# Longer load lead and restaged weight, operand and gate fetches in the seven-product retention projection

A Trainium2 kernel in Tile, reviewed for correctness before it was run.

## The reference

~~~python
import math
import jax, jax.numpy as jnp
from jax import lax
import numpy as np
D_MODEL = 1024
BATCH = 1
SEQ = 1024
DEPTH = 1
GRID_W = 64
CTX_LEN = 256
NA_HEADS = 8
NA_HEAD_DIM = 64
NA_WIN_H = 8
NA_WIN_W = 16
RET_HEADS = 4
RET_QK_DIM = 128
RET_V_DIM = 256
RET_CHUNK = 128
D_FF = int(math.ceil(8 * D_MODEL / 3 / 128)) * 128
CONV_W = 3
ROPE_BASE = 10000.0
EPS = 1e-6
NA_W = NA_HEADS * NA_HEAD_DIM
RET_QK_W = RET_HEADS * RET_QK_DIM
RET_V_W = RET_HEADS * RET_V_DIM
IN_SPLITS = [NA_W, NA_W, NA_W, RET_QK_W, RET_QK_W, RET_V_W, RET_V_W, D_MODEL, D_MODEL]
IN_COLS = sum(IN_SPLITS)
IN_OFFSETS = [int(o) for o in np.cumsum(IN_SPLITS)[:-1]]
kernel_name = "hybrid_natten_retention_convffn_dit"
def _rmsnorm(x, g):
    xf = x.astype(jnp.float32)
    y = xf * lax.rsqrt(jnp.mean(xf * xf, axis=-1, keepdims=True) + EPS)
    return y.astype(x.dtype) * g
def _modulate(h, shift, scale):
    return h * (1.0 + scale) + shift
def _heads(t, n_heads):
    b, n, _ = t.shape
    return t.reshape(b, n, n_heads, -1).transpose(0, 2, 1, 3)
def _merge_heads(t):
    b, h, n, d = t.shape
    return t.transpose(0, 2, 1, 3).reshape(b, n, h * d)
def _rope_axis(t, pos):
    nf = t.shape[-1] // 2
    inv = ROPE_BASE ** (-jnp.arange(nf, dtype=jnp.float32) / nf)
    ang = pos.astype(jnp.float32)[:, None] * inv[None, :]
    cos = jnp.cos(ang).astype(t.dtype)
    sin = jnp.sin(ang).astype(t.dtype)
    t1, t2 = t[..., :nf], t[..., nf:]
    return jnp.concatenate([t1 * cos - t2 * sin, t1 * sin + t2 * cos], axis=-1)
def _rope2d(t, rows, cols):
    half = t.shape[-1] // 2
    return jnp.concatenate([_rope_axis(t[..., :half], rows), _rope_axis(t[..., half:], cols)], axis=-1)
def _na_latent(q, k, v, kc, vc, rpb):
    b, h, n_rows, w, hd = q.shape
    kh = min(NA_WIN_H, n_rows)
    kw = NA_WIN_W
    cols = np.arange(w)
    c_start = np.clip(cols - kw // 2, 0, w - kw)
    cidx = c_start[:, None] + np.arange(kw)[None, :]
    dc = cidx - cols[:, None] + (NA_WIN_W - 1)
    qs = q * (hd ** -0.5)
    def row_block(r):
        r_start = jnp.clip(r - kh // 2, 0, n_rows - kh)
        kb = lax.dynamic_slice_in_dim(k, r_start, kh, axis=2)
        vb = lax.dynamic_slice_in_dim(v, r_start, kh, axis=2)
        k_win = kb[:, :, :, cidx]
        v_win = vb[:, :, :, cidx]
        q_row = lax.dynamic_index_in_dim(qs, r, axis=2, keepdims=False)
        dr = r_start + jnp.arange(kh) - r + (NA_WIN_H - 1)
        bias = rpb[:, dr[None, :, None], dc[:, None, :]]
        s_loc = jnp.einsum('bhqd,bhiqjd->bhqij', q_row, k_win) + bias[None]
        s_loc = s_loc.reshape(b, h, w, kh * kw)
        s_ctx = jnp.einsum('bhqd,bhcd->bhqc', q_row, kc)
        p = jax.nn.softmax(jnp.concatenate([s_loc, s_ctx], axis=-1).astype(jnp.float32), axis=-1).astype(v.dtype)
        p_loc = p[..., :kh * kw].reshape(b, h, w, kh, kw)
        p_ctx = p[..., kh * kw:]
        return (jnp.einsum('bhqij,bhiqjd->bhqd', p_loc, v_win)
                + jnp.einsum('bhqc,bhcd->bhqd', p_ctx, vc))
    out = lax.map(row_block, jnp.arange(n_rows))
    return out.transpose(1, 2, 0, 3, 4)
def _na_context(qc, kc, vc):
    s = jnp.einsum('bhqd,bhkd->bhqk', qc * (qc.shape[-1] ** -0.5), kc)
    p = jax.nn.softmax(s.astype(jnp.float32), axis=-1).astype(vc.dtype)
    return jnp.einsum('bhqk,bhkd->bhqd', p, vc)
def _ret_scan(q, k, v, log_g, s0, strict):
    b, h, n, dk = q.shape
    dv = v.shape[-1]
    L = RET_CHUNK
    nc = n // L
    lg = log_g.astype(jnp.float32)
    pos = jnp.arange(L, dtype=jnp.float32)
    diff = pos[:, None] - pos[None, :]
    keep = (diff > 0) if strict else (diff >= 0)
    dmat = jnp.where(keep[None], jnp.exp(lg[:, None, None] * jnp.maximum(diff, 0.0)[None]), 0.0).astype(q.dtype)
    xi = jnp.exp(lg[:, None] * (pos + 1.0)[None]).astype(q.dtype)[None, :, :, None]
    zeta = jnp.exp(lg[:, None] * (L - 1.0 - pos)[None]).astype(q.dtype)[None, :, :, None]
    g_chunk = jnp.exp(lg * L).astype(q.dtype)[None, :, None, None]
    def to_chunks(t):
        return t.reshape(b, h, nc, L, t.shape[-1]).transpose(2, 0, 1, 3, 4)
    def step(state, qkv):
        qc, kc, vc = qkv
        scores = jnp.einsum('bhld,bhmd->bhlm', qc, kc) * dmat
        out = (jnp.einsum('bhlm,bhmv->bhlv', scores, vc)
               + jnp.einsum('bhld,bhdv->bhlv', qc, state) * xi)
        state = g_chunk * state + jnp.einsum('bhmd,bhmv->bhdv', kc * zeta, vc)
        return state, out
    s_fin, outs = lax.scan(step, s0, (to_chunks(q), to_chunks(k), to_chunks(v)))
    return outs.transpose(1, 2, 0, 3, 4).reshape(b, h, n, dv), s_fin
def _bi_retention(q, k, v, lg_f, lg_b, s_f, s_b):
    o_f, sf = _ret_scan(q, k, v, lg_f, s_f, False)
    o_b, sb = _ret_scan(jnp.flip(q, 2), jnp.flip(k, 2), jnp.flip(v, 2), lg_b, s_b, True)
    return o_f + jnp.flip(o_b, 2), sf, sb
def _ret_output(o, g):
    of = o.astype(jnp.float32)
    mu = jnp.mean(of, axis=-1, keepdims=True)
    var = jnp.mean(jnp.square(of - mu), axis=-1, keepdims=True)
    on = ((of - mu) * lax.rsqrt(var + EPS)).astype(o.dtype)
    return _merge_heads(on) * jax.nn.silu(g)
def _merge(o_na, o_ret, gate_na, gate_ret, w_proj_na, w_proj_ret, w_out):
    merged = jax.nn.sigmoid(gate_na) * (o_na @ w_proj_na) + jax.nn.sigmoid(gate_ret) * (o_ret @ w_proj_ret)
    return merged @ w_out
def _conv_ffn(h, w_up, conv_w, conv_b, w_down):
    u = h @ w_up
    n = u.shape[1]
    pad = CONV_W // 2
    up = jnp.pad(u, ((0, 0), (pad, pad), (0, 0)))
    u = sum(up[:, i:i + n] * conv_w[i] for i in range(CONV_W)) + conv_b
    a, val = jnp.split(u, 2, axis=-1)
    return (jax.nn.silu(a) * val) @ w_down
def setup_inputs(seed: int = 0) -> dict:
    key = jax.random.key(seed)
    ks = jax.random.split(key, 20)
    def nrm(k, shape, s):
        return jax.random.normal(k, shape, jnp.float32) * s
    base_decay = jnp.asarray(np.log(1.0 - 2.0 ** (-5.0 - np.arange(RET_HEADS))), jnp.float32)
    return {
        "x": nrm(ks[0], (BATCH, SEQ, D_MODEL), 1.0),
        "c": nrm(ks[1], (BATCH, D_MODEL), 1.0),
        "ctx": nrm(ks[2], (BATCH, CTX_LEN, D_MODEL), 1.0),
        "c_ctx": nrm(ks[3], (D_MODEL,), 1.0),
        "w_ada": nrm(ks[4], (DEPTH, D_MODEL, 6 * D_MODEL), 0.5 * D_MODEL ** -0.5),
        "b_ada": nrm(ks[5], (DEPTH, 6 * D_MODEL), 0.01),
        "norm1_g": 1.0 + nrm(ks[6], (DEPTH, D_MODEL), 0.01),
        "w_in": nrm(ks[7], (DEPTH, D_MODEL, IN_COLS), D_MODEL ** -0.5),
        "na_rpb": nrm(ks[8], (DEPTH, NA_HEADS, 2 * NA_WIN_H - 1, 2 * NA_WIN_W - 1), 0.1),
        "ret_log_decay_fwd": base_decay[None] * (1.0 + nrm(ks[9], (DEPTH, RET_HEADS), 0.05)),
        "ret_log_decay_bwd": base_decay[None] * (1.0 + nrm(ks[10], (DEPTH, RET_HEADS), 0.05)),
        "w_proj_na": nrm(ks[11], (DEPTH, NA_W, D_MODEL), NA_W ** -0.5),
        "w_proj_ret": nrm(ks[12], (DEPTH, RET_V_W, D_MODEL), RET_V_W ** -0.5),
        "w_out": nrm(ks[13], (DEPTH, D_MODEL, D_MODEL), D_MODEL ** -0.5),
        "norm2_g": 1.0 + nrm(ks[14], (DEPTH, D_MODEL), 0.01),
        "w_up": nrm(ks[15], (DEPTH, D_MODEL, 2 * D_FF), D_MODEL ** -0.5),
        "conv_w": nrm(ks[16], (DEPTH, CONV_W, 2 * D_FF), CONV_W ** -0.5),
        "conv_b": nrm(ks[17], (DEPTH, 2 * D_FF), 0.01),
        "w_down": nrm(ks[18], (DEPTH, D_FF, D_MODEL), D_FF ** -0.5),
        "final_norm_g": 1.0 + nrm(ks[19], (D_MODEL,), 0.01),
    }
def reference(x, c, ctx, c_ctx, w_ada, b_ada, norm1_g, w_in, na_rpb, ret_log_decay_fwd,
              ret_log_decay_bwd, w_proj_na, w_proj_ret, w_out, norm2_g, w_up, conv_w, conv_b,
              w_down, final_norm_g):
    b, n, _ = x.shape
    n_rows = n // GRID_W
    t = jnp.arange(n)
    rows = t // GRID_W
    cols = t % GRID_W
    c_silu = jax.nn.silu(c)[:, None, :]
    cctx_silu = jax.nn.silu(c_ctx)[None, :]
    for l in range(DEPTH):
        last = l == DEPTH - 1
        sh1, sc1, g1, sh2, sc2, g2 = jnp.split(c_silu @ w_ada[l] + b_ada[l], 6, axis=-1)
        csh1, csc1, cg1, csh2, csc2, cg2 = jnp.split(cctx_silu @ w_ada[l] + b_ada[l], 6, axis=-1)
        hx = _modulate(_rmsnorm(x, norm1_g[l]), sh1, sc1)
        hc = _modulate(_rmsnorm(ctx, norm1_g[l]), csh1, csc1)
        (xq, xk, xv, xrq, xrk, xrv, xrg, xga, xgb) = jnp.split(hx @ w_in[l], IN_OFFSETS, axis=-1)
        (cq, ck, cv, crq, crk, crv, crg, cga, cgb) = jnp.split(hc @ w_in[l], IN_OFFSETS, axis=-1)
        kc_na, vc_na = _heads(ck, NA_HEADS), _heads(cv, NA_HEADS)
        grid = lambda tt: _heads(tt, NA_HEADS).reshape(b, NA_HEADS, n_rows, GRID_W, NA_HEAD_DIM)
        o_na = _na_latent(grid(xq), grid(xk), grid(xv), kc_na, vc_na, na_rpb[l])
        o_na = _merge_heads(o_na.reshape(b, NA_HEADS, n, NA_HEAD_DIM))
        rk_scale = RET_QK_DIM ** -0.5
        qc_r, kc_r, vc_r = _heads(crq, RET_HEADS), _heads(crk, RET_HEADS) * rk_scale, _heads(crv, RET_HEADS)
        s_zero = jnp.zeros((b, RET_HEADS, RET_QK_DIM, RET_V_DIM), x.dtype)
        o_ret_c, s_f, s_b = _bi_retention(qc_r, kc_r, vc_r, ret_log_decay_fwd[l], ret_log_decay_bwd[l], s_zero, s_zero)
        q_r = _rope2d(_heads(xrq, RET_HEADS), rows, cols)
        k_r = _rope2d(_heads(xrk, RET_HEADS), rows, cols) * rk_scale
        o_ret_x, _, _ = _bi_retention(q_r, k_r, _heads(xrv, RET_HEADS), ret_log_decay_fwd[l], ret_log_decay_bwd[l], s_f, s_b)
        o_ret = _ret_output(o_ret_x, xrg)
        x = x + g1 * _merge(o_na, o_ret, xga, xgb, w_proj_na[l], w_proj_ret[l], w_out[l])
        hx2 = _modulate(_rmsnorm(x, norm2_g[l]), sh2, sc2)
        x = x + g2 * _conv_ffn(hx2, w_up[l], conv_w[l], conv_b[l], w_down[l])
        if not last:
            o_na_c = _merge_heads(_na_context(_heads(cq, NA_HEADS), kc_na, vc_na))
            o_ret_c = _ret_output(o_ret_c, crg)
            ctx = ctx + cg1 * _merge(o_na_c, o_ret_c, cga, cgb, w_proj_na[l], w_proj_ret[l], w_out[l])
            hc2 = _modulate(_rmsnorm(ctx, norm2_g[l]), csh2, csc2)
            ctx = ctx + cg2 * _conv_ffn(hc2, w_up[l], conv_w[l], conv_b[l], w_down[l])
    return _rmsnorm(x, final_norm_g)
_drawn_inputs = setup_inputs
def setup_inputs(seed=0):
    import zlib
    import numpy as np
    out = dict(_drawn_inputs(seed))
    spreads = {}
    factors = {'b_ada': 5.403,
     'norm1_g': 8.0,
     'na_rpb': 8.0,
     'norm2_g': 8.0,
     'conv_b': 8.0,
     'final_norm_g': 5.673}
    for name, (base, spread) in spreads.items():
        noise = np.random.default_rng([zlib.crc32(name.encode()), seed]).standard_normal(out[name].shape)
        drawn = base * np.exp(spread * noise) if base else spread * noise
        out[name] = __import__('jax').numpy.asarray(drawn.astype(out[name].dtype))
    for name, factor in factors.items():
        out[name] = (out[name] * factor).astype(out[name].dtype)
    return out
~~~

## The kernel before

This version passed the check below.

Parts that the change does not touch are left out, as marked.

~~~python
from contextlib import nullcontext
import concourse.bass as bass
import concourse.tile as tile
from concourse import mybir
from concourse._compat import with_exitstack
from concourse.masks import make_identity
F32 = mybir.dt.float32
F32R = mybir.dt.float32r
AF = mybir.ActivationFunctionType
ALU = mybir.AluOpType
AX = mybir.AxisListType
PSUM = bass.MemoryType.PSUM
DRAM = bass.MemoryType.DRAM
P = 128
D = 1024
KB = D // P
T = 1024
NTB = T // P
C = 256
NCB = C // P
GW = 64
GR = T // GW
NJ = 8
NA_HEADS = 8
HD = 64
NPAIR = NA_HEADS // 2
RH = 4
DV = 256
FF = 2816
NF = FF // P
NPE = KB // 2
EPS = 1e-6
RKS = 128.0 ** -0.5
NEG = -1.0e30
@with_exitstack
def tile_hybrid_layer(ctx, tc: tile.TileContext, io, dbg=None):
    nc = tc.nc
    vec, act, pool, pe, sync = nc.vector, nc.scalar, nc.gpsimd, nc.tensor, nc.sync
    def sb(name, side, bufs=1):
        return tc.alloc_tile_pool(name=name, bufs=bufs, side=side, reuse_waits="tile")
    def ps(name, side, bufs=1):
        return tc.alloc_tile_pool(name=name, bufs=bufs, side=side, space=PSUM, reuse_waits="tile")
    dram = tc.alloc_tile_pool(name="dram", bufs=1, space=DRAM)
    d_ona = dram.tile([NPAIR, P, T], F32, name="d_ona")
    d_on = dram.tile([2, 2, NPAIR, P, 512], F32, name="d_on")
    d_b = dram.tile([KB, 2, P, 512], F32, name="d_b")
    d_r = dram.tile([2, NPAIR, 2, 512], F32, name="d_r")
    d_oret = dram.tile([RH * 2, P, T], F32, name="d_oret")
    d_x1 = dram.tile([T, D], F32, name="d_x1")
    d_ada = dram.tile([32, P], F32, name="d_ada")
    d_s = dram.tile([8, 4, P, 512], F32, name="d_s")
    d_g = dram.tile([RH + KB, 4, P, 512], F32, name="d_g")
    d_gate = dram.tile([2 * KB, 2, P, 512], F32, name="d_gate")
    d_pn = dram.tile([KB, 2, P, 512], F32, name="d_pn")
    d_orr = dram.tile([RH * 2, P, T], F32, name="d_orr")
    d_a = dram.tile([7, NF // 2, P, 512], F32, name="d_a")
    d_h = dram.tile([NTB // 2, P, KB, P], F32, name="d_h")
    d_t = dram.tile([4, NTB // 2, P, KB // 2, P], F32, name="d_t")
    d_w = dram.tile([NF // 2, 4, P, 512], F32, name="d_w")
    d_p = dram.tile([KB // 2, 4, P, 512], F32, name="d_p")
    d_rt = dram.tile([2, KB // 2, P, 512], F32, name="d_rt")
    cpool = sb("const", "left")
    edge = sb("edge", "right")
    tick = cpool.tile([P, 16], F32, name="pad")[:, 0:1]
    ex = cpool.tile([P, 5], F32, name="ex")
    edge.tile([P, 24], F32, name="pad")
    def const(name, shape):
        t = cpool.tile(shape, F32, name=name)
        sync.dma_start(t, io[name])
        return t
    ident = cpool.tile([P, P], F32, name="ident")
    make_identity(nc, ident)
    mhalf = cpool.tile([P, NTB + NCB], F32, name="mhalf")
    pool.memset(mhalf, -0.5)
    col = cpool.tile([P, 48], F32, name="col")
    rcol = cpool.tile([P, NPAIR, 2, NJ], F32, name="rcol")
    wpool = sb("wstream", "left")
    def split(hi, lo, src, lo_eng=None):
        act.copy(hi, src)
        (lo_eng or vec).tensor_tensor(lo, src, hi.bitcast(F32), ALU.subtract)
    def rawload(src, pin=lambda ins: ins):
        raw = wpool.tile([P, 512], F32, tag="raw", bufs=3, name="raw")
        pin(sync.dma_start(raw, src))
        return raw
    def wtile():
        return wpool.tile([P, 2, 512], F32R, tag="wc", bufs=6, name="wc")
# ... lines 87 to 115 left out
    hc = [hcpool.tile([P, KB, C], F32R, name="hc0"), {}]
# ... lines 117 to 120 left out
    def hxs(which, half):
        return lambda k: hxp(which, k, half * 512, 512)
    def hcs(which):
        return lambda k: hcp(which, k, 0, C)
    csp = sb("cs", "right")
    s0 = sb("start", "right")
    p0 = ps("start_ps", "right")
    ssq = cpool.tile([P, NTB + NCB], F32, name="ssq")
    rstd = cpool.tile([P, NTB + NCB], F32, name="rstd")
    xs, xT = {}, {}
    def s_tile(tag, bufs, n=D):
        return s0.tile([P, n], F32, tag=tag, bufs=bufs, name=tag)
# ... lines 133 to 143 left out
    def low(grid, half, kb, dt):
        p, n = (hxpool, 512) if grid else (hcpool, C)
        return p.tile([P, n], dt, tag=f"low{half}{kb}", name="low")
    for kb in (*range(KB // 2, KB), *range(KB // 2)):
        for half in range(2):
            hx[0][kb, half] = hxpool.tile([P, 512], F32R, tag=f"high{half}{kb}", name="hx0")
# ... lines 150 to 152 left out
    def p_tile(tag):
        return p0.tile([P, 512], F32, tag=tag, bufs=2 if tag == "tp" else 3, name=tag)
# ... lines 155 to 160 left out
    def transp(tb, kbs, tags=None, idle=0):
        grid, half, i = tb < NTB, tb // 4 % 2 if tb < NTB else 0, tb % 4 if tb < NTB else tb - NTB
        for n, kb in enumerate(kbs):
            if i == 0 and (grid or kb % 2 == 0):
                tps[grid, half, kb] = p_tile(tags[n])
                if not grid:
# ... lines 167 to 191 left out
    ccin = s0.tile([P, KB, 2], F32, name="ccin")
    ccol = s0.tile([P, KB, 32], F32, name="ccol")
    vec.memset(ccol, 0.0)
    cs2 = csp.tile([P, D], F32, name="cs")
# ... lines 196 to 205 left out
    GROUPS = [[kb] for kb in range(4)] + [[4, 5], [6, 7]]
    QS = [2 * len(kbs) for kbs in GROUPS]
    sel, sel4 = s0.tile([P, 4], F32, name="sel"), s0.tile([P, 2], F32, name="sel4")
# ... lines 209 to 223 left out
    def ag_ev(g, eng):
        arow_s[g] = s0.tile([P, 256], F32, tag="arow", bufs=1, name="arow")
# ... lines 226 to 240 left out
    acol = cpool.tile([P, 2, KB, 2], F32, name="acol")
# ... lines 242 to 264 left out
    def mm_tile():
        return pmm.tile([P, 512], F32, tag="mm", bufs=2, name="mm")
# ... lines 267 to 273 left out
    def gate_fill(p, tag, bufs, g, wg):
        db, br = g
        for half in range(2):
            m = mm_tile()
            yield from chain(m, wg, hxs(0, half), hxs(1, half), STEP)
            t = p.tile([P, 512], F32, tag=tag, bufs=bufs, name="gs")
# ... lines 280 to 284 left out
    STEP = 3
    NA_FILL = 5
    RET_FILL = 3
    NK = T + C
# ... lines 289 to 295 left out
    def place_lows():
        for i in range(2):
            kls.append([na.tile([P, NK], F32R, name=f"kL{i}{h}") for h in range(2)])
# ... lines 299 to 301 left out
    class Pair:
        def __init__(self, pr):
            self.pr = pr
            self.qS = [na.tile([P, T], F32R, tag=f"qS{h}", bufs=2, name=f"qS{h}") for h in range(2)]
            self.kH = [na.tile([P, NK], F32R, tag=f"kH{h}", bufs=2, name=f"kH{h}") for h in range(2)]
            self.kL = kls[pr % 2]
            self.vT = na.tile([P, NK], F32, tag="vT", bufs=1, name="vT")
# ... lines 309 to 347 left out
        def values(self):
            self.V = na.tile([P, NJ + NCB, 2, 2, HD], F32R, tag="V", bufs=1, name="V")
            for g0, n in ((0, 4), (4, 4), (8, 2)):
                tp = pna.tile([P, 4, 2, HD], F32, tag="pt", bufs=2, name="vtp")
# ... lines 352 to 356 left out
        def load_bias(self):
            self.bias = []
            for h in range(2):
                t = na.tile([P, 896], F32, tag="bias", bufs=2, name="bias")
                sync.dma_start(t, io["na_bias"][self.pr * 2 + h])
                self.bias.append(t)
    class Unit:
# ... lines 364 to 370 left out
        def scores(self):
            j, nl, nt, k0, pair = self.j, self.nl, self.nt, self.g0 * P, self.pair
            boff = 0 if j == 0 else (640 if j == NJ - 1 else 256)
            sl = [pna.tile([P, 512], F32, tag="sl", bufs=2, name="sl") for _ in range(2)]
            sc = pna.tile([P, 2, 512], F32, tag="sc", bufs=1, name="sc")[:, :, :C]
            self.st = st = na.tile([P, 16], F32, tag="st", bufs=3, name="st")
            self.Pm = Pm = [na.tile([P, 640], F32, tag="P", bufs=2, name="P") for _ in range(2)]
# ... lines 378 to 394 left out
        def transp(self, part):
            if part == 0:
                self.PT = [na.tile([P, 5, 2, P], F32R, tag="PT", bufs=2, name="PT") for _ in range(2)]
                for h in range(2):
                    tp = pna.tile([P, 4, P], F32, tag="pt", bufs=2, name="ptp")
                    for c in range(4):
                        pe.transpose(tp[:, c], self.Pm[h][:, c * P : (c + 1) * P], ident)
                    PT = self.PT[h]
                    act.copy(PT[:, 0:4, 0], tp)
                    vec.tensor_tensor(PT[:, 0:4, 1], tp, PT[:, 0:4, 0].bitcast(F32), ALU.subtract)
            elif self.nch == 5:
                tp = pna.tile([P, 4, P], F32, tag="pt", bufs=2, name="ptp")
                for h in range(2):
                    pe.transpose(tp[:, h], self.Pm[h][:, 4 * P : 5 * P], ident)
                for h in range(2):
                    PT = self.PT[h]
                    act.copy(PT[:, 4, 0], tp[:, h])
                    vec.tensor_tensor(PT[:, 4, 1], tp[:, h], PT[:, 4, 0].bitcast(F32), ALU.subtract)
        def values(self):
            R = pna.tile([P, 2, 2 * P], F32, tag="pt", bufs=2, name="R")
# ... lines 415 to 418 left out
            self.rs = rs = na.tile([P, 2, P], F32, tag="rs", bufs=2, name="rs")
# ... lines 420 to 429 left out
    def ada_load():
        w = na.tile([P, D], F32, tag="aw", bufs=2, name="aw")
# ... lines 432 to 440 left out
    KH = KB // 2
    NH, EARLY, PRE = NF // 2, 4, 4
# ... lines 443 to 475 left out
    dec = cpool.tile([P, RH, 6], F32, name="dec")
# ... lines 477 to 513 left out
    def ctx_mm(t):
        m = mt[0, t, 2] = pna.tile([P, 512], F32, tag="pt", bufs=2, name="cm")
        mm_a(m[:, :C], first[t], hcs(0), hcs(1))
    ch = {}
    with tc.manual_schedule():
# ... lines 519 to 826 left out
        ):
            na.tile(shape, dt, tag=tag, bufs=bufs, name=tag)
        place = na.tile([P, NJ + NCB, 2, 2, HD], F32R, tag="V", bufs=1, name="place").rearrange("p g h i d -> p (g h i d)")
# ... lines 830 to 915 left out
    na.tile([P, 2, P], F32, tag="rs", bufs=2, name="rs")
# ... lines 917 to 952 left out
    rt_ps = pna.tile([P, 512], F32, tag="pt", bufs=2, name="rtp")
    pe.transpose(rt_ps[: 2 * NPAIR * NJ, :P], rcol.rearrange("p a h j -> p (a h j)"), ident)
    rrow = na.tile([P, 2, P], F32, tag="rs", bufs=2, name="rrow")
# ... lines 956 to 963 left out
    cosT = rc.tile([P, NTB + 1, 2, 32], F32, name="rope")
    sync.dma_start(cosT, io["rope"])
    Dm = rc.tile([P, RH, P], F32, name="Dm")
    def decay_masks():
        dtab = rt.tile([P, 4, P], F32, tag="nrm", bufs=2, name="dtab")
        sync.dma_start(dtab, io["dtab"])
        for h in range(RH):
            f, b = lg[:, 0, h : h + 1], lg[:, 1, h : h + 1]
            e1 = rt.tile([P, 2, P], F32, tag="A0", bufs=1, name="e1")[:, 0]
# ... lines 973 to 977 left out
    class Head:
        def __init__(self, h):
# ... lines 980 to 987 left out
            for kb in (4, 5, 0, 1, 6, 7, 2, 3) if h > 1 else self.kbs:
                t = rt.tile([P, 2, 512], F32R, tag="wx", bufs=6, name="wx") if kb >= (KH if h else 6) else None
                self.wr[kb] = wload(io["w_ret"][h, kb], into=t)
            self.init = [rt.tile([P, DV], F32, tag=f"init{i}", bufs=2, name=f"init{i}") for i in range(2)]
# ... lines 992 to 997 left out
        def front(self, i):
# ... lines 999 to 1008 left out
            self.v[i] = v = rt.tile([P, 2, DV], F32R, tag=f"v{vtag}", bufs=1, name="v")
            act.copy(v[:, 0], m[:, 256:512])
            vec.tensor_tensor(v[:, 1], m[:, 256:512], v[:, 0].bitcast(F32), ALU.subtract)
            r0 = rt.tile([P, 2, 2, 2, 32], F32, tag="r0", bufs=2, name="r0")
# ... lines 1013 to 1016 left out
            r1 = rt.tile([P, 2, 2, 2, 32], F32, tag="r1", bufs=2, name="r1")
# ... lines 1018 to 1025 left out
        def turn(self, i):
# ... lines 1027 to 1029 left out
            tp = prt.tile([P, 2, P], F32, tag="s", bufs=2, name="tp")
            for q in range(2):
                pe.transpose(tp[:, q], self.r0[i][:, q], ident)
            self.qk[tb] = qkt = rt.tile([P, 2, 2, P], F32R, tag=f"qk{tb}", bufs=1, name="qk")
            act.copy(qkt[:, 0], tp)
            vec.tensor_tensor(qkt[:, 1], tp, qkt[:, 0].bitcast(F32), ALU.subtract)
        def state(self, i):
            k, v = self.r0[i][:, 1], self.v[i]
            kz = rt.tile([P, 2, 2, P], F32R, tag="kz", bufs=2, name="kz")
            dS = prt.tile([P, 2, DV], F32, tag="w", bufs=2, name="dS")
            need = {NCB: (self.ci,), NCB + NTB - 1: (self.oi,)}.get(i, (0, 1))
            for d in need:
                act.activation(kz[:, d, 0], k, AF.Copy, scale=self.dec(d))
# ... lines 1043 to 1056 left out
            if n + 1 < NTB:
                nx = self.order[n + 1]
                s = rt.tile([P, DV], F32, tag=f"st{nx}", bufs=1, name="st")
                vec.scalar_tensor_tensor(s, self.sts[tb], self.dec(4 + self.ci), dS[:, self.ci], ALU.mult, ALU.add)
                self.sts[nx] = s
            if n > 0:
                d = rt.tile([P, DV], F32, tag=f"ds{tb}", bufs=1, name="ds")
                act.copy(d, dS[:, self.oi])
                self.dss[tb] = d
        def mix_a(self, n):
# ... lines 1067 to 1069 left out
            SS = rt.tile([P, 2, 2, DV], F32R, tag="SS", bufs=1, name="SS")
# ... lines 1071 to 1073 left out
            if n + 1 < NTB:
                self.run = rt.tile([P, DV], F32, tag="run", bufs=2, name="run")
                vec.scalar_tensor_tensor(self.run, run, self.dec(4 + self.oi), self.dss[tb], ALU.mult, ALU.add)
            Ap = prt.tile([P, 2, P], F32, tag="s", bufs=2, name="Ap")
            pe.matmul(Ap, k[:, 0], q, start=True, stop=False, skip_group_check=True)
            pe.matmul(Ap[:, 0], k[:, 1], q[:, 0], start=False, stop=True, skip_group_check=True)
            A0 = rt.tile([P, 2, P], F32, tag="A0", bufs=1, name="A0")
            self.A[n] = A = rt.tile([P, 2, P], F32R, tag="Ahl", bufs=2, name="A")
# ... lines 1082 to 1084 left out
            Q = prt.tile([P, 2, DV], F32, tag="w", bufs=2, name="Q")
            SSf = SS.rearrange("p l i v -> p l (i v)")
            mm3(Q.rearrange("p i v -> p (i v)"), q[:, 0], q[:, 1], SSf[:, 0], SSf[:, 1], True, True)
            self.o[n] = o = rt.tile([P, DV], F32, tag="o", bufs=3, name="o")
            act.activation(o, Q[:, 0], AF.Copy, scale=self.dec(2))
            vec.scalar_tensor_tensor(o, Q[:, 1], self.dec(3), o, ALU.mult, ALU.add)
        def mix_b(self, n):
            A, v, o = self.A[n], self.v[self.order.index(self.back[n]) + NCB], self.o[n]
            O = prt.tile([P, DV], F32, tag="O", bufs=2, name="O")
            mm3(O, A[:, 0], A[:, 1], v[:, 0], v[:, 1], True, True)
            vec.tensor_tensor(o, O, o, ALU.add)
            bs = rt.tile([P, 6], F32, tag="bs", bufs=2, name="bs")
            mvr = rt.tile([P, 4], F32, tag="mvr", bufs=2, name="mvr")
# ... lines 1098 to 1102 left out
        def mix_c(self, n):
            tb, o = self.back[n], self.o[n]
            tp = prt.tile([P, 2, P], F32, tag="s", bufs=2, name="tpo")
# ... lines 1106 to 1108 left out
            ot = rt.tile([P, 2, P], F32, tag="ot", bufs=2, name="ot")
# ... lines 1110 to 1125 left out
    def shares():
        for half in range(2):
            for pr in range(NPAIR):
                o, r = (rt.tile([P, 512], F32, tag="nrm", bufs=2, name=n) for n in ("osum", "rrep"))
                part = lambda t: t.rearrange("p (j x) -> p j x", j=NJ)
                late(sync.dma_start(part(o), local(d_ona[pr], half)))
                for h in range(2):
# ... lines 1133 to 1135 left out
                hi, lo = (t.rearrange("p (r j c) -> p r j c", j=NJ, c=8) for t in (r.bitcast(F32R), rt.tile([P, 512], F32R, tag="kz", bufs=2, name="olo")))
# ... lines 1137 to 1167 left out
    for h in range(RH):
        head = Head(h)
        for i in range(NCB + NTB):
# ... lines 1171 to 1174 left out
            if h == 0 and i == NCB:
                decay_masks()
            if (h == 1 and i >= 1) or h == 2 or (h == 3 and i < 5):
                next(share, None)
    def tail():
# ... lines 1180 to 1182 left out
    STEP = 2
# ... lines 1184 to 1206 left out
    KH = KB // 2
    def g_ps(name):
        return pg.tile([P, 512], F32, tag="g", bufs=6, name=name)
    def g_raw(name):
        return rr.tile([P, 512], F32, tag="r", bufs=10, name=name)
    hxT = {c: [tg.tile([P, KH, 512], F32R, name=f"hx{c}{i}") for i in range(2)] for c in ("T2", "T1", "T3", "T4")}
    ona = [[p_.tile([P, NPAIR, 512], F32R, name=f"ona{half}{i}") for i in range(2)] for half, p_ in enumerate((onp, onap))]
# ... lines 1214 to 1288 left out
    HALVES = {"B11": (0, 0), "B21": (KH, 0), "B22": (KH, 1)}
# ... lines 1290 to 1292 left out
    class Gates(Seven):
# ... lines 1294 to 1307 left out
        def tmp(self):
            return gr.tile([P, 512], F32, tag="p", bufs=6, name="pu")
# ... lines 1310 to 1316 left out
        def dst(self, b, half):
            self.c[b, half] = gr.tile([P, 512], F32, tag="c", bufs=5, name="c")
# ... lines 1319 to 1321 left out
        def fetch(self, b, half):
            if self.kind == "ret" or b == 0:
                self.o = gr.tile([P, 512], F32, tag="o", bufs=2, name="o")
# ... lines 1325 to 1336 left out
        def rows(self, b, half, t):
            i, k = self.n // 2, 2 * (self.n % 2) + b
            rows[i, half, k] = r = row_tile("low", k) if half and not i else t
            vec.tensor_tensor(r, t, self.o, ALU.mult)
            if i or not half:
                pool.dma_start(d_orr[KH * i + k, :, half * 512 : half * 512 + 512], r)
            both = (i, 1 - half, k) in rows
# ... lines 1344 to 1351 left out
            if i and both:
                t4 = gr.tile([P, 512], F32, tag="c", bufs=5, name="t4")
                vec.tensor_tensor(t4, rows[1, 0, k], rows["T1", k], ALU.subtract)
                pool.dma_start(d_rt[1, k], t4)
    def row_tile(which, k):
        return hxpool.tile([P, 512], F32, tag=f"{which}1{k}", bufs=1, name="row")
# ... lines 1358 to 1360 left out
    a2 = cpool.tile([P, KB], F32, name="a2")
    def second_cols():
        pool.tensor_tensor(col[:, 16:48], col[:, 16:48], bcol[:, 16:48], ALU.add)
        pool.tensor_scalar(a2, col[:, 32:40], 1.0, None, ALU.add)
        pool.tensor_tensor(a2, a2, gcol[:, 1], ALU.mult)
        tpa = g_ps("tpa")
        pe.transpose(tpa[:32, :P], col[:, 16:48], ident)
        arow = ap_.tile([32, P], F32, name="arow")
        act.copy(arow, tpa[:32, :P])
        sync.dma_start(d_ada, arow)
    hs = [hx_sums(k) for k in range(KH)]
    order = [(db, half) for d0 in (KH, 0) for half in range(2) for db in range(d0, d0 + 4)]
    sgt, stores = {}, []
    def sg_load(n):
        db, half = order[n]
        if (db, 0) in spilled:
            sgt[n] = onap.tile([P, 512], F32, tag="pn", bufs=5, name="sgt")
            late(sync.dma_start(sgt[n], d_gate[2 * db, half]))
    for n, (db, half) in enumerate(order):
        if n in (5, 6):
            k = len(wpn) - KH
            raw, wc = rawload(io["w_pna"][k, 0], late), wtile()
            late(act.copy(wc[:, 0], raw))
            late(vec.tensor_tensor(wc[:, 1], raw, wc[:, 0].bitcast(F32), ALU.subtract))
            wpn[k] = [wc]
        for k, at in enumerate(((0, 1, 2), (0, 3, 4), (3, 7, 8), (5, 9, 10))):
            for _ in range(at.count(n)):
                next(hs[k])
        if n + 2 < len(order):
            sg_load(n + 2)
        m = g_ps("pn")
        mm_a(m, wpn[db], lambda k: ona[half][0][:, k], lambda k: ona[half][1][:, k])
        if n in sgt:
            t = sgt[n]
            late(act.activation(t, t, AF.Sigmoid))
            late(vec.tensor_tensor(t, m, t, ALU.mult))
        else:
            t = onap.tile([P, 512], F32, tag="pn", bufs=5, name="pnt")
            late(act.copy(t, m))
        if n == 8:
            second_cols()
        if stores:
            late(sync.dma_start(*stores.pop()))
        stores.append((d_pn[db, half], t))
    late(sync.dma_start(*stores.pop()))
    gu[0].load()
    ap_.release()
    onap.release()
    gr = sb("gates", "right")
    PRET = (("A11", "B11"), ("S2", "T2"), ("A12", "B21"), ("S3", "T3"), ("A22", "T4"), ("S1", "T1"), ("S4", "B22"))
    xraw, xop, wraw, wop_ = {}, {}, {}, {}
    def x_load(p, k, tile):
        c = PRET[p][1]
        if c == "T2":
            xraw[p, k] = rows["T1", k]
        elif c == "T3":
            xraw[p, k] = rows[0, 1, k]
        else:
            xraw[p, k] = t = tile()
            i, half = HALVES.get(c, (0, 0))
            sync.dma_start(t, d_rt[int(c[1] == "4"), k] if c[0] == "T" else d_orr[i + k, :, half * 512 : half * 512 + 512])
    def x_split(p, k):
        r, i = ((0, 0), (0, KH), (1, KH))[(0, 1, 2, 0, 1, 2, 1)[p]]
        xop[p, k] = [hxpool.tile([P, 512], F32R, tag=f"{t}{r}{i + k}", bufs=1, name="xop") for t in ("high", "low")]
        split(*xop[p, k], xraw.pop((p, k)))
    def w_load(p, n):
        a = PRET[p][0]
        if a[0] == "A":
            src = io["w_pret"][n + KH * (int(a[1]) - 1), int(a[2]) - 1]
        else:
            src = d_p[n, {"1": 0, "2": 1, "3": 2, "4": 3}[a[1]]]
        if p == 0 or n % 2:
            wraw[p, n] = rawload(src)
        else:
            wraw[p, n] = gtile(1, F32, "wr")
            sync.dma_start(wraw[p, n], src)
    def w_split(p, n):
        wop_[p, n] = wc = wtile()
        split(wc[:, 0], wc[:, 1], wraw.pop((p, n)))
    steps = interleaved(0, len(gu))
    last = len(gu) - 1
    marks = {steps.index((last, k)): k for k in range(7)}
    for n, (i, k) in enumerate(steps):
        gu[i].step(k)
        if k in (1, 2, 3):
            puts(pret_sums if n < 40 else up_sums, (gu[i].u3 if k == 3 else gu[i].u2)[:, 0:1], 2)
        if n in marks:
            m = marks[n]
            if m < 4:
                x_load(0, m, lambda: g_raw("xr"))
            if 0 < m < 5:
                x_split(0, m - 1)
            if m in (4, 5):
                w_load(0, m - 4)
            if m > 4:
                w_split(0, m - 5)
            if m == 6:
                for c in range(KH):
                    x_load(1, c, None)
                    x_split(1, c)
    gr.release()
    tg.release()
    rr.release()
    onp.release()
    gpool = [sb(f"gates{i}", "right") for i in range(2)]
    def gtile(half, dt, name):
        return gpool[half].tile([P, 512], dt, tag="g", bufs=2 * KB + 1, name=name)
    sg = {}
    wop = sb("wout", "right")
    gate1 = wop.tile([P, D], F32, name="gate1")
    def brow(i, t):
        sync.dma_start(t, d_ada[8 * i : 8 * i + 8].rearrange("a b -> (a b)").unsqueeze(0).to_broadcast([P, D]))
        return t
    def merge_load(db, half):
        sg[db, half] = t = [gtile(half, F32, "sg") for _ in range(2)]
        sync.dma_start(t[0], d_pn[db, half])
        sync.dma_start(t[1], d_gate[2 * db + 1, half])
    def merge_gate(db, half):
        t = sg[db, half][1]
        if (db, 1) in spilled:
            act.activation(t, t, AF.Sigmoid)
    def merged(db, half, src):
        s_, g = sg[db, half]
        vec.tensor_tensor(g, src, g, ALU.mult)
        pool.tensor_tensor(g, g, s_, ALU.add)
    mg = {}
    def merge(db, half):
        g = sg[db, half][1]
        mg[db, half] = h_, l_ = gtile(half, F32R, "mh"), gtile(half, F32R, "ml")
        split(h_, l_, g)
    wo, woraw = {}, {}
    def wo_load(kb, dh=0):
        woraw[kb, dh] = raw = gtile(1, F32, "wr") if dh == 0 else wpool.tile([P, 512], F32, tag="raw", bufs=3, name="raw")
        sync.dma_start(raw, io["w_out"][dh, kb])
    def wo_split(kb, dh=0):
        if dh == 0:
            wo[kb, dh] = t = wop.tile([P, 2, 512], F32R, tag="wo", bufs=KB, name="wo")
        else:
            wo[kb, dh] = t = wop.tile([P, 2, 512], F32R, tag="wx", bufs=2, name="wx") if kb >= 6 else wtile()
        split(t[:, 0], t[:, 1], woraw.pop((kb, dh)))
    def p_bank(g, n):
        return g_ps("pr") if g == 0 or n > 1 else mm_tile()
    pb, p1, u2, u3 = {}, {}, {}, {}
    GROUP = (0, 1, 0, 1, 1, 0, 0)
    AHEAD = {0: 2, 1: 3, 2: 4, 3: 5, 5: 6}
    WO = {1: (0, 1), 2: (2, 3), 3: (4, 5), 4: (6,), 5: (7,)}
    WX = {24: (6,), 25: (7,), 26: (0, 1), 27: (2, 3)}
    NQ = 7 * KH
    def loads(q):
        p, n = divmod(q, KH)
        if p in AHEAD:
            x_load(AHEAD[p], n, lambda: gtile(1, F32, "xr"))
        if q + 2 < NQ:
            w_load(*divmod(q + 2, KH))
        for kb in WO.get(q, ()):
            wo_load(kb)
        for kb in WX.get(q, ()):
            wo_load(kb, 1)
    def product(q):
        p, n = divmod(q, KH)
        if p < 2:
            pb[p, n] = p_bank(p, n)
        bank, w = pb[GROUP[p], n], wop_[p, n]
        for k in range(KH):
            open3(bank, w[:, 0, k * P : (k + 1) * P], w[:, 1, k * P : (k + 1) * P], *xop[p, k], p in (0, 1, 5) and k == 0, p in (2, 4, 6) and k == KH - 1)
    def evacuated(q):
        p, n = divmod(q, KH)
        bank = pb[GROUP[p], n]
        if p == 0:
            p1[n] = row_tile("high", n)
            act.copy(p1[n], bank)
        elif p == 1:
            u2[n] = gtile(1, F32, "u2")
            vec.tensor_tensor(u2[n], p1[n], bank, ALU.subtract)
        elif p == 2:
            merged(n, 0, bank)
        elif p == 3:
            u3[n] = row_tile("low", n)
            vec.tensor_tensor(u3[n], bank, p1[n], ALU.subtract)
        elif p == 4:
            vec.tensor_tensor(p1[n], bank, p1[n], ALU.subtract)
            merged(n + KH, 0, p1[n])
        elif p == 5:
            vec.tensor_tensor(u3[n], u3[n], bank, ALU.subtract)
            merged(n + KH, 1, u3[n])
        else:
            vec.tensor_tensor(u2[n], u2[n], bank, ALU.add)
            merged(n, 1, u2[n])
    with tc.manual_schedule():
        for q in (0, 1):
            loads(q)
        for q in range(NQ + 1):
            p, n = divmod(q, KH)
            if q + 2 < NQ:
                loads(q + 2)
            for q0, b, half in ((5, 0, 0), (13, KH, 0), (17, KH, 1), (22, 0, 1)):
                if 0 <= q - q0 < KH:
                    merge_load(b + q - q0, half)
            if q == 10:
                brow(0, gate1)
            if q < NQ:
                product(q)
            if q:
                evacuated(q - 1)
            if q + 2 < NQ:
                w_split(*divmod(q + 2, KH))
            if p in AHEAD:
                x_split(AHEAD[p], n)
            for kb in WO.get(q, ()):
                wo_split(kb)
            for kb in WX.get(q, ()):
                wo_split(kb, 1)
            for q0, half in ((8, 0), (24, 1)):
                if 0 <= q - q0 < KH:
                    merge_gate(q - q0, half)
            for q0, b in ((10, 0), (18, KH)):
                if 0 <= q - q0 < KH:
                    merge(b + q - q0, 0)
    hxpool.release()
    pg.release()
    pmm.release()
    h2p = sb("h2", "left")
    h2 = [[h2p.tile([P, 2, 512], F32R, tag="h2", bufs=KB, name="h2a") for _ in range(KB)], None]
    op = sb("outp", "right")
    po = ps("out_ps", "left")
    pu = [ps("u_ps0", "right")]
    def out_proj(tb):
        half, ts = tb // 4, slice((tb % 4) * P, (tb % 4 + 1) * P)
        x1 = op.tile([P, D], F32, tag="x1", bufs=3, name="x1")
        xr = op.tile([P, D], F32, tag="xn", bufs=2, name="xn")
        sync.dma_start(x1, io["x"][tb * P : (tb + 1) * P])
        for dh in range(2):
            cs = slice(dh * 512, dh * 512 + 512)
            m = po.tile([P, 512], F32, tag="o", bufs=2, name="om")
            for kb in range(KB):
                wc = wo[kb, dh]
                h_, l_ = mg[kb, half]
                mm3(m, h_[:, ts], l_[:, ts], wc[:, 0], wc[:, 1], kb == 0, kb == KB - 1)
            vec.tensor_tensor(xr[:, cs], m, gate1[:, cs], ALU.mult)
            vec.tensor_tensor(x1[:, cs], xr[:, cs], x1[:, cs], ALU.add)
        sync.dma_start(d_x1[tb * P : (tb + 1) * P], x1)
        ss = op.tile([P, 2], F32, tag="ss", bufs=2, name="ss")
        act.activation(xr, x1, AF.Square, accum_out=ss[:, 0:1])
        vec.tensor_scalar(ss[:, 0:1], ss[:, 0:1], 1.0 / D, EPS, ALU.mult, ALU.add)
        pool.tensor_tensor(ss[:, 1:2], ss[:, 0:1], mhalf[:, 0:1], ALU.pow)
        vec.tensor_scalar(xr, x1, ss[:, 1:2], None, ALU.mult)
        return xr
    vos = {}
    def norm_out(tb, xr):
        half, ts = tb // 4, slice((tb % 4) * P, (tb % 4 + 1) * P)
        if tb == 4:
            h2[1] = {kb: (gtile(0, F32R, "h2h"), gtile(0, F32R, "h2l")) for kb in range(KH, KB)}
            for b in range(4):
                vos[b] = [gtile(0, F32, "vo").rearrange("p (k t) -> p k t", t=P) for _ in range(2)]
                for i, t in enumerate(vos[b]):
                    sync.dma_start(t, d_h[b, :, i * KH : (i + 1) * KH])
        vr = op.tile([P, KB, P], F32, tag="v", bufs=2, name="v")
        for kg in range(2):
            tp = po.tile([P, 4, P], F32, tag="t", bufs=2, name="tp2")
            for k in range(4):
                pe.transpose(tp[:, k], xr[:, (kg * 4 + k) * P : (kg * 4 + k + 1) * P], ident)
            for k in range(4):
                kb = kg * 4 + k
                a, sh = a2[:, kb : kb + 1], col[:, 24 + kb : 25 + kb]
                v = vr[:, kb]
                if half and kb < KH:
                    act.activation(v, tp[:, k], AF.Identity, bias=sh, scale=a)
                    continue
                vec.tensor_scalar(v, tp[:, k], a, sh, ALU.mult, ALU.add)
                t = h2[half][kb]
                h_, l_ = (t[:, 0, ts], t[:, 1, ts]) if half == 0 else (t[0][:, ts], t[1][:, ts])
                act.activation(h_, tp[:, k], AF.Identity, bias=sh, scale=a)
                vec.tensor_tensor(l_, v, h_.bitcast(F32), ALU.subtract)
        if half == 0:
            sync.dma_start(d_h[tb], vr)
            return
        (b11, b21), (b12, b22) = vos[tb - 4], (vr[:, :KH], vr[:, KH:])
        vec.tensor_tensor(b11, b11, b12, ALU.subtract)
# ... lines 1639 to 1647 left out
    def u_bank(n):
        return pu[n % 2].tile([P, 512], F32, tag="u", bufs=4, name="u")
    class Opening:
# ... lines 1651 to 1658 left out
        def split(self, k, into=None):
            w = wtile() if into is None else None
            self.w[k] = w = (w[:, 0], w[:, 1]) if into is None else [gtile(0, F32R, into) for _ in range(2)]
            split(*w, self.raw[k])
        def prod(self, k):
            c = ("B11", "B21", "B22")[k]
            if k == 0:
                self.X, self.p1 = u_bank(0 if self.n < 3 else 1), gtile(0, F32, "pu")
            elif k == 2:
                self.Z = u_bank(self.n)
# ... lines 1669 to 1673 left out
        def keep_z(self):
            self.z = rp.tile([P, 512], F32, tag="r", bufs=12, name="zs")
            act.copy(self.z, self.Z)
        def keep(self, u=None):
            self.u = u
            self.c = u[:, 0:512] if u is not None else rp.tile([P, 512], F32, tag="r", bufs=12, name="cs")
            act.copy(self.c, self.X)
    A11, A12, A22, S1, S2, S3, S4 = range(7)
    class Stream:
        def __init__(self, srcs, ahead):
            self.srcs, self.ahead, self.tiles, self.n = srcs, ahead, {}, 0
        def get(self, src):
            n = self.n
            assert self.srcs[n] == src
# ... lines 1688 to 1692 left out
    def conv(j, gate, value):
        at = tap.tile([P, T], F32, tag="act", bufs=3, name="at")
        ta = tap.tile([P, T], F32, tag="ta", bufs=1, name="ta")
# ... lines 1696 to 1717 left out
    class Up(Seven):
# ... lines 1719 to 1727 left out
        def raw(self, src):
            return ur_load(src) if src is not None else rp.tile([P, 512], F32, tag="r", bufs=12, name="s")
        def tmp(self):
            return gtile(0, F32, "pu")
        def banks(self):
            self.X, self.Y, self.Z = (u_bank(self.n) for _ in range(3))
# ... lines 1734 to 1746 left out
    class Later(Up):
# ... lines 1748 to 1752 left out
        def step(self, m):
# ... lines 1754 to 1765 left out
            if n == 3:
                self.u = [self.o.u or uu_tile(), uu_tile()]
                if self.o.u is None:
                    act.copy(self.dst(0, 0), self.o.c)
# ... lines 1770 to 1776 left out
    DOWN = (("A11", "B11"), ("S2", "T2"), ("A12", "B21"), ("S3", "T3"), ("S1", "T1"), ("A22", "T4"), ("S4", "B22"))
# ... lines 1778 to 1784 left out
    with tc.manual_schedule():
        for kb in (4, 5):
            wo[kb, 1] = wload(io["w_out"][1, kb], into=op.tile([P, 2, 512], F32R, tag="wx", bufs=2, name="wx"))
        nx = out_proj(0)
    opening = [Opening(n) for n in range(EARLY)]
    o0, o1, o2, o3 = opening
    xr = None
    for tb in range(NTB):
        if tb == NTB - 1:
# ... lines 1794 to 1805 left out
        if tb:
            norm_out(tb - 1, xr)
        xr = nx
    for _ in up_sums:
        pass
    with tc.manual_schedule():
# ... lines 1812 to 1814 left out
        o1.keep_p()
        ts, vr = slice(3 * P, 4 * P), [gtile(0, F32, "vr").rearrange("p (k t) -> p k t", t=P) for _ in range(2)]
        tps7 = [po.tile([P, 4, P], F32, tag="t", bufs=2, name="tp2") for _ in range(2)]
        o0.prod(1)
        for kg in (1, 0):
            for k in range(4):
                pe.transpose(tps7[kg][:, k], xr[:, (4 * kg + k) * P : (4 * kg + k + 1) * P], ident)
        o1.prod(1)
        op.release()
# ... lines 1824 to 1828 left out
        def ur_load(src):
            t = rp.tile([P, 512], F32, tag="r", bufs=12, name="ur")
            sync.dma_start(t, src)
            return t
        def uu_tile():
            return tap.tile([P, T], F32, tag="uu", bufs=4, name="uu")
        combs = {c: [tpl.tile([P, 4, KH, P], F32R, name=f"T{c}{i}") for i in range(2)] for c in (1, 0, 2, 3)}
# ... lines 1836 to 1852 left out
        (b11, b21), (b12, b22) = vos[3], vr
        t2, t3 = (gtile(0, F32, "vt").rearrange("p (k t) -> p k t", t=P) for _ in range(2))
        for kb in (*range(KH, KB), *range(KH)):
            v, tp, a, sh = vr[kb // KH][:, kb % KH], tps7[kb // 4][:, kb % 4], a2[:, kb : kb + 1], col[:, 24 + kb : 25 + kb]
# ... lines 1857 to 1908 left out
    cw = tap.tile([P, 2 * NF, 3], F32, name="cw")
    sync.dma_start(cw, io["conv_w"])
    cb = tap.tile([P, 2 * NF], F32, name="cb")
# ... lines 1912 to 1919 left out
    for _, i, n in sorted(order):
        if i or n > 1:
            units[i].step(n)
        if n in (1, 3) and i >= EARLY - 1:
# ... lines 1924 to 1934 left out
    fg = dp.tile([P, D], F32, name="fg")
    sync.dma_start(fg, io["final_g"].to_broadcast([P, D]))
    gate2 = brow(3, dp.tile([P, D], F32, name="gate2"))
    ssf = dp.tile([P, NTB, 6], F32, name="ssf")
    QB = NTB // 2
    NL = 4
    def dw_tile(tag, bufs):
        return dp.tile([P, 512], F32, tag=tag, bufs=bufs, name=tag)
    def operands(p, j):
        a, w = h2p.tile([P, 2, 512], F32R, tag="h2", bufs=KB, name="ahl"), wtile()
        for t, c in zip((a, w), DOWN[p]):
            src = stream.get((j, c))
            if c == "A12":
                act.activation(t[:, 0], src, AF.Copy, scale=-1.0)
# ... lines 1949 to 1952 left out
    def rows_of(tb, dh):
        t = dw_tile("xr", 4)
        sync.dma_start(t, d_x1[tb * P : (tb + 1) * P, dh * 512 : dh * 512 + 512])
        return t
    def gs(dh):
        return slice(dh * 512, dh * 512 + 512)
    banks = [[pd[g].tile([P, 512], F32, tag="y", bufs=4, name="y") for _ in range(QB)] for g in range(2)]
# ... lines 1960 to 1987 left out
    stream = Stream([(j, c) for p in DOWN for j in range(NH) for c in p], 8)
    p1, u2, u3 = ([gtile(0, F32, "pd") for _ in range(QB)] for _ in range(3))
    steps(0, range(NH), True, False)
    for b in range(QB):
# ... lines 1992 to 2030 left out
    with tc.manual_schedule():
        tl = [operands(6, j) for j in range(NH - NL, NH)]
        for b in range(QB):
            ts = slice(b * P, (b + 1) * P)
            z, junk = dw_tile("z", 6), dw_tile("xr", 4)
            part[b, 1] = z
            last = b == QB - 1
# ... lines 2038 to 2070 left out
def layout(inputs):
# ... lines 2072 to 2074 left out
    out = {"x": ac(g["x"][0]), "ctx": ac(g["ctx"][0])}
    cols = lambda v: v.reshape(-1, P).T
    out["cvec"] = ac(np.stack([g["c"][0], g["c_ctx"]]))
    w_ada, b_ada = g["w_ada"][0], g["b_ada"][0]
# ... lines 2079 to 2091 left out
    o_k, o_v, o_rq, o_rk, o_rv, o_rg, o_ga, o_gb = 512, 1024, 1536, 2048, 2560, 3584, 4608, 5632
    blk = lambda off: w_in[:, off : off + P]
    out["w_qkv"] = ac(np.stack([np.stack([stat(blk(o + p * P)) for o in (0, o_k, o_v)]) for p in range(NPAIR)]))
    out["w_ret"] = ac(
# ... lines 2096 to 2144 left out
def build(nc, arrays):
    io = {k: nc.dram_tensor(f"in_{k}", a.shape, mybir.dt.from_np(a.dtype), kind="ExternalInput").ap() for k, a in arrays.items()}
    io["out"] = nc.dram_tensor("out_0_dram", (T, D), F32, kind="ExternalOutput").ap()
# ... lines 2148 to 2158 left out
~~~

## The change

The change gives the retention output projection's manually ordered loop a load lead of three steps instead of two, so weights, row operands and `w_out` blocks arrive further ahead of their splits. Raw weight tiles are dealt out differently between the three-slot `raw` ring and the `gates1` pool. The operand and `w_out` work is spread to one block per step through `XS` and `WO`. Two of the merge fetches move one step later so the `gates1` pool still holds everything in flight.

~~~diff
--- before.py
+++ after.py
@@ -1428,9 +1428,9 @@
         if a[0] == "A":
             src = io["w_pret"][n + KH * (int(a[1]) - 1), int(a[2]) - 1]
         else:
             src = d_p[n, {"1": 0, "2": 1, "3": 2, "4": 3}[a[1]]]
-        if p == 0 or n % 2:
+        if n % 2 == 0 or (p, n) == (0, 1):
             wraw[p, n] = rawload(src)
         else:
             wraw[p, n] = gtile(1, F32, "wr")
             sync.dma_start(wraw[p, n], src)
@@ -1449,10 +1449,10 @@
             if m < 4:
                 x_load(0, m, lambda: g_raw("xr"))
             if 0 < m < 5:
                 x_split(0, m - 1)
-            if m in (4, 5):
-                w_load(0, m - 4)
+            for n_ in {4: (0, 1), 5: (2,)}.get(m, ()):
+                w_load(0, n_)
             if m > 4:
                 w_split(0, m - 5)
             if m == 6:
                 for c in range(KH):
@@ -1501,20 +1501,19 @@
     def p_bank(g, n):
         return g_ps("pr") if g == 0 or n > 1 else mm_tile()
     pb, p1, u2, u3 = {}, {}, {}, {}
     GROUP = (0, 1, 0, 1, 1, 0, 0)
-    AHEAD = {0: 2, 1: 3, 2: 4, 3: 5, 5: 6}
-    WO = {1: (0, 1), 2: (2, 3), 3: (4, 5), 4: (6,), 5: (7,)}
+    XS = {q0 + k: (p, k) for p, q0 in ((2, 2), (3, 6), (4, 10), (5, 14), (6, 20)) for k in range(KH)}
+    WO = {2 + kb: kb for kb in range(KB)}
     WX = {24: (6,), 25: (7,), 26: (0, 1), 27: (2, 3)}
     NQ = 7 * KH
     def loads(q):
-        p, n = divmod(q, KH)
-        if p in AHEAD:
-            x_load(AHEAD[p], n, lambda: gtile(1, F32, "xr"))
-        if q + 2 < NQ:
+        if q in XS:
+            x_load(*XS[q], lambda: gtile(1, F32, "xr"))
+        if 3 <= q + 2 < NQ:
             w_load(*divmod(q + 2, KH))
-        for kb in WO.get(q, ()):
-            wo_load(kb)
+        if q in WO:
+            wo_load(WO[q])
         for kb in WX.get(q, ()):
             wo_load(kb, 1)
     def product(q):
         p, n = divmod(q, KH)
@@ -1546,15 +1545,13 @@
         else:
             vec.tensor_tensor(u2[n], u2[n], bank, ALU.add)
             merged(n, 1, u2[n])
     with tc.manual_schedule():
-        for q in (0, 1):
+        for q in (1, 2):
             loads(q)
         for q in range(NQ + 1):
-            p, n = divmod(q, KH)
-            if q + 2 < NQ:
-                loads(q + 2)
-            for q0, b, half in ((5, 0, 0), (13, KH, 0), (17, KH, 1), (22, 0, 1)):
+            loads(q + 3)
+            for q0, b, half in ((5, 0, 0), (13, KH, 0), (18, KH, 1), (23, 0, 1)):
                 if 0 <= q - q0 < KH:
                     merge_load(b + q - q0, half)
             if q == 10:
                 brow(0, gate1)
@@ -1563,12 +1560,12 @@
             if q:
                 evacuated(q - 1)
             if q + 2 < NQ:
                 w_split(*divmod(q + 2, KH))
-            if p in AHEAD:
-                x_split(AHEAD[p], n)
-            for kb in WO.get(q, ()):
-                wo_split(kb)
+            if q in XS:
+                x_split(*XS[q])
+            if q in WO:
+                wo_split(WO[q])
             for kb in WX.get(q, ()):
                 wo_split(kb, 1)
             for q0, half in ((8, 0), (24, 1)):
                 if 0 <= q - q0 < KH:
~~~

## The check

The check is the build for the chip, then a run in the instruction-level simulator with its race detector on. The run must end, and the outputs must be finite and agree with the reference within bounds. The ways it can end:

A. it passes
B. a data race: two accesses to the same memory (SBUF, PSUM or DRAM) that nothing orders, a PSUM bank conflict among them
C. a semaphore race: a wait that different increments can meet, or an increment or clear that is not ordered with a wait and can change what the wait sees
D. deadlock or hang: instructions wait on each other for ever, whether the build finds the cycle, the simulator stops, or the run times out
E. NaN or inf turns up in an output or on the way
F. wrong values: finite, but they differ from the reference by more than the check allows
G. a read of memory that was never written or still holds another tile's data, or an access out of bounds
H. the build refuses the kernel: no space, an operand or instruction that the hardware rules do not allow, or a check of the builder such as low-precision accumulation
I. the chip stops the program with an error

## The review, before the run

Indexing first. `XS` maps p=2 to steps 2–5, p=3 to 6–9, p=4 to 10–13, p=5 to 14–17 and p=6 to 20–23. Each split precedes its products (8, 12, 16, 20, 24). Each also follows the last product on the `hxpool` tags it takes over: p=3 replaces p=0 (done at 3), p=4 replaces p=1 (7), p=5 replaces p=2 (11), p=6 replaces p=4 (19). `rows[0, 1, k]` is read by step 9, and `u3` takes `low1k` from step 13. Safe.

Weights: steps 0–2 are loaded in the marks, `loads(1)` brings (0,3), and `loads(q + 3)` brings index q+5, which is split at q+3. Every weight is loaded once before its split. `loads` past the end does nothing. Safe.

`wc` ring: about three weights are live plus four late `w_out` blocks, which stays within six. The `wo` ring has eight slots for eight blocks. Safe.

`gates1`, 17 slots: at q=21 there are four `u2`, eight `sg`, three `xr` and two `wr`, which is exactly 17. At q=22 it is 15, and later it is no more. The move from 17 to 18 is needed for this; at the old place q=20 would need 18. Safe.

PSUM grouping, numerics and DRAM layouts are unchanged.

The `raw` ring has three slots, and this is the doubtful place. The late blocks `WX = {24: (6,), 25: (7,), 26: (0, 1), 27: (2, 3)}` are now loaded at q=21, 22, 23 and 24, but still split at q=24–27. First writes in order are w24, w26, wo6, wo7, wo0, wo1, wo2, wo3. With three slots, each waits for the one three places back:
- wo7 waits for w24 (split q=22).
- wo0 waits for w26 (q=24).
- wo1 waits for wo6 (q=24).
- wo2 waits for wo7 (q=25).
- wo3 waits for wo0, split at q=26.

Waiting for a split written later is not fatal in itself. The old version did it too: wo7 waited for w25, split later in the same step. What matters is what sits behind the waiting DMA on the sync queue.

At q=24 the order on sync is wo2, wo3, then `merge_load(1, 1)`, because `(23, 0, 1)` puts db 1 at q=24 after `loads(27)`. So the DMAs into `sg[1, 1]` stand behind wo3, which needs the release of wo0. That release needs both halves of `wo_split(0, 1)` at q=26, including its subtract on vec.

At q=26 the order on vec is `evacuated(25)` and then `wo_split(0, 1)`. `evacuated(25)` is p=6, n=1 and calls `merged(1, 1, u2[1])`. Its `vec.tensor_tensor(g, src, g, ALU.mult)` reads `sg[1, 1][1]`, the tile the blocked DMA must fill.

The cycle is: `merged(1, 1)` waits for `merge_load(1, 1)`, which is behind wo3 on sync; wo3 waits for wo0's subtract, which is behind `merged(1, 1)` on vec. If `(1, 1)` is in `spilled`, `merge_gate(1, 1)` at q=25 closes the same loop on act even earlier, ahead of wo0's `act.copy`.

The old version escaped. There `merge_load(1, 1)` was at q=23, and wo2 and wo3 were loaded at q=25. Only `merge_load(3, 1)` stood behind wo3, and its first use was at q=27 or 28, after wo0's split at q=26. The new version moves the late `w_out` loads one step earlier and the half-1 merge loads one step later, so they cross.

`merge_load(0, 1)` at q=23 stands behind wo1. Wo1 is freed by the q=24 splits, which precede `merge_gate(0, 1)`, so that one is fine.

The block is under `tc.manual_schedule()`, so the written order per engine should hold and sync cannot pass wo3. The remaining doubt is whether the scheduler would let the ready merge DMA overtake. If it may, nothing else here looks broken. The least trusted place is the pair `loads(q + 3)` and `(23, 0, 1)`.

Chances: A 13%, B 1%, C 1%, D 80%, E 1%, F 1%, G 1%, H 2%, I 0%.

Forecast: D.

## The result

The version deadlocked.

~~~text
DeadlockException: Deadlock detected!
Tile raw_10993 (needed by I-10994, InstDMACopy from kernel.py::1494) is waiting for a slot of tag 'raw' (without tag= or offset=, a tile's tag is its name) of pool 'wstream' (bufs=3); all of that tag's slots are held by raw_10961, raw_10963, raw_10991.
If the tiles on a line above must be live at the same time, raise bufs= for their tag or give some of them another tag.
  line 2152, in kernel: build(nc, arrays)
  line 2145, in build: with tile.TileContext(nc) as tc:
~~~

## The repair

A later version passed the same check. Against the failing version:

~~~diff
--- before.py
+++ after.py
@@ -1499,28 +1499,27 @@
             wo[kb, dh] = t = wop.tile([P, 2, 512], F32R, tag="wx", bufs=2, name="wx") if kb >= 6 else wtile()
         split(t[:, 0], t[:, 1], woraw.pop((kb, dh)))
     def p_bank(g, n):
         return g_ps("pr") if g == 0 or n > 1 else mm_tile()
     pb, p1, u2, u3 = {}, {}, {}, {}
     GROUP = (0, 1, 0, 1, 1, 0, 0)
     XS = {q0 + k: (p, k) for p, q0 in ((2, 2), (3, 6), (4, 10), (5, 14), (6, 20)) for k in range(KH)}
     WO = {2 + kb: kb for kb in range(KB)}
     WX = {24: (6,), 25: (7,), 26: (0, 1), 27: (2, 3)}
+    WX_LOAD = {22: (6,), 23: (7,), 24: (0, 1), 25: (2,), 26: (3,)}
     NQ = 7 * KH
     def loads(q):
         if q in XS:
             x_load(*XS[q], lambda: gtile(1, F32, "xr"))
         if 3 <= q + 2 < NQ:
             w_load(*divmod(q + 2, KH))
         if q in WO:
             wo_load(WO[q])
-        for kb in WX.get(q, ()):
-            wo_load(kb, 1)
     def product(q):
         p, n = divmod(q, KH)
         if p < 2:
             pb[p, n] = p_bank(p, n)
         bank, w = pb[GROUP[p], n], wop_[p, n]
         for k in range(KH):
             open3(bank, w[:, 0, k * P : (k + 1) * P], w[:, 1, k * P : (k + 1) * P], *xop[p, k], p in (0, 1, 5) and k == 0, p in (2, 4, 6) and k == KH - 1)
     def evacuated(q):
         p, n = divmod(q, KH)
@@ -1543,22 +1542,24 @@
             vec.tensor_tensor(u3[n], u3[n], bank, ALU.subtract)
             merged(n + KH, 1, u3[n])
         else:
             vec.tensor_tensor(u2[n], u2[n], bank, ALU.add)
             merged(n, 1, u2[n])
     with tc.manual_schedule():
         for q in (1, 2):
             loads(q)
         for q in range(NQ + 1):
-            loads(q + 3)
             for q0, b, half in ((5, 0, 0), (13, KH, 0), (18, KH, 1), (23, 0, 1)):
                 if 0 <= q - q0 < KH:
                     merge_load(b + q - q0, half)
+            loads(q + 3)
+            for kb in WX_LOAD.get(q, ()):
+                wo_load(kb, 1)
             if q == 10:
                 brow(0, gate1)
             if q < NQ:
                 product(q)
             if q:
                 evacuated(q - 1)
             if q + 2 < NQ:
                 w_split(*divmod(q + 2, KH))
             if q in XS:
~~~

## Which parts matter

Each of these was run through the same check:

- only the part of the repair at lines 1508 to 1508 (from `NQ = 7 * KH`) of the failing version: deadlocked, as before
- the repair without its part at lines 1516 to 1517 (from `for kb in WX.get(q, ()):`) of the failing version: passed the check
- the repair without its part at lines 1552 to 1552 (from `loads(q + 3)`) of the failing version: passed the check

## Why

The fault is a crossing of two fetch streams on the sync queue. `loads(q + 3)` issues the late `w_out` blocks of `WX` one trip earlier than before. `(23, 0, 1)` issues the half-1 merge fetches one trip later. The splits in `WX = {24: (6,), 25: (7,), 26: (0, 1), 27: (2, 3)}` stay where they were.

Call the raw tile of `wo_load(kb, 1)` wo-kb, and that of weight index i w-i. The last first writes of this block on tag `raw` (`bufs=3`) are w24 (trip 19), w26 and wo6 (21), wo7 (22), wo0 and wo1 (23), wo2 and wo3 (24). Each needs the slot of the tile three places back, so wo3 needs wo0's slot. Wo0 is read by `wo_split(0, 1)`, written at trip 26.

At trip 24 the code order is wo2, wo3, then `merge_load(1, 1)`. At trip 26 it is `evacuated(25)`, which calls `merged(1, 1, u2[1])`, then `wo_split(0, 1)`. The waits follow:
- wo3's DMA (trip 24) waits for the subtract in `wo_split(0, 1)` (trip 26, vec).
- That subtract stands on vec behind `vec.tensor_tensor(g, src, g, ALU.mult)` of `merged(1, 1)`.
- That multiply waits for the DMA filling `sg[1, 1][1]`.
- That DMA stands on sync behind wo3.

The message fits. Line 1494, counted from the repair's hunk, is the `sync.dma_start` of `wo_load`. Take tile and instruction numbers as one counter, and `open3` (body left out) as three matmuls. Tile 10963 as wo1 has its DMA at 10964. The rest of trip 23 takes 4 numbers for `merge_load(0, 1)`, 12 for the product, 3 for `evacuated(22)`, 3 for `w_split` and 4 for `x_split`. That makes 26 and ends at 10990. Trip 24 has no weight load left, so 10991 is wo2 and 10993 is wo3. The holders are wo0, wo1 and wo2.

The earlier version had the same three-back wait of wo3 on wo0, but loaded wo3 at trip 25. Only `merge_load(3, 1)` stood behind it, and that is first needed at trip 27 or 28.

The repair loads the late blocks through `WX_LOAD` at trips 22 to 26, after the trip's merge fetches. Wo3 still waits for wo0, but it is issued at trip 26 behind `merge_load(3, 1)`. No merge fetch is left behind it, so the cycle is gone; this is a cure. The active lines are the inserted `wo_load` loop, through its trips, its place in the trip or both. The table alone deadlocked as before, since nothing reads it.

Deleting the `WX` loop in `loads` is not needed for the pass. With that loop kept, each of the six blocks is loaded twice. `woraw` keeps the second tile, and the first has no reader and frees its slot after its DMA. Keeping the early `loads(q + 3)` also passed: that call then runs twice a trip, and the later tiles are the ones read. Left out one at a time, neither deletion changes the outcome; each avoids duplicate transfers.

In both passing variants the tiles that are read are loaded at the later trips and also after the merge fetches. The runs therefore do not separate the delay from the reordering. Traced by hand, either alone breaks the cycle (not run). With the merge fetches first and the old `WX` trips, `merge_load(1, 1)` precedes wo3, and `sg[2, 1]` is first needed after wo0's split. With the later trips but the old order, only `merge_load(3, 1)` stands behind wo3.

`spilled` is set in lines left out. If it holds `(1, 1)`, `merge_gate(1, 1)` on act at trip 25 closes a second cycle. The one on vec needs no such condition.

## On a chip

The build stopped, so no program reached a chip. The same queue order with real semaphore waits would hang there, because the waits form a cycle that nothing outside can break. This rests on the code and on the Trainium skill, "Debugging Trainium Hangs", which lists an unsatisfiable set of dependencies or semaphore waits as a cause of hangs.

## The review in hindsight

The review named both the class and the cycle. The deciding step was to list the first writes of the `raw` ring, find that "wo3 waits for wo0, split at q=26", and then ask what stood behind that DMA: "What matters is what sits behind the waiting DMA on the sync queue." From there it matched `merge_load(1, 1)` at trip 24 with its reader in `evacuated(25)`, which is written before wo0's split on vec.

The comparison with the earlier version was sound too. It saw that the same ring wait existed there and was harmless, and that two one-trip moves in opposite directions made the streams cross. The tile and holders in the message agree with the predicted wo3 waiting behind wo0, wo1 and wo2.

Its one open doubt, whether the ready merge DMA might overtake wo3, was fairly stated. The result agrees with the written order being kept. One step is loosely argued: three live weights plus four late `w_out` blocks on the `wc` ring would make seven, not six. Its conclusion stands, because the late blocks on that ring are first written at trips 26 and 27, when at most two weights are still live.

## What to carry to other kernels

When a change moves loads earlier or later under a manual schedule, list the first writes of each small ring and find the split that frees each slot. Under a manual schedule of its engine, a DMA that waits for a slot blocks every fetch written after it in that region on the same queue. Check that none of those fetches feeds, directly or through other engines, an instruction standing ahead of the freeing split on any engine the split uses. Repeat the check for every other stream on that queue, because two shifts of one trip in opposite directions were enough to close a cycle here.
